# A change to a kernel

A Trainium2 kernel in raw Bass. Each change is traced through the code before it is run; then its result is given, and at the end why.

## The inputs

From the reference program:

~~~python
D_MODEL = 1024
BATCH = 1
SEQ = 256
DEPTH = 2
CHUNK = 64
N_A_LAYERS = DEPTH // 2
N_B_LAYERS = DEPTH - N_A_LAYERS
EPS = 1e-6
MA_HEADS = 8
MA_QK = 64
MA_V = D_MODEL // MA_HEADS
MA_CONV = 4
MA_QK_COLS = 2 * MA_HEADS * MA_QK
MA_PROJ = MA_QK_COLS + 2 * D_MODEL + 2 * MA_HEADS
SB_HEADS = 16
SB_DIM = D_MODEL // SB_HEADS
SB_BLOCK = 128
PEER_HEADS = 8
PEER_NKEYS = 128
PEER_EXPERTS = PEER_NKEYS * PEER_NKEYS
PEER_QDIM = 256
PEER_TOPK = 16
PEER_BLOCK = 128
N_EVEN = (DEPTH + 1) // 2
N_ODD = DEPTH // 2
DIFF_HEADS = 4
DIFF_QK_DIM = 64
DIFF_V_DIM = 2 * DIFF_QK_DIM
ATTN_Q_BLOCK = 128
MOBA_HEADS = 4
MOBA_HEAD_DIM = 128
MOBA_BLOCK = 256
MOBA_TOPK = 3
MOBA_Q_CHUNK = 64
DIFF_QK_W = DIFF_HEADS * 2 * DIFF_QK_DIM
DIFF_V_W = DIFF_HEADS * DIFF_V_DIM
MOBA_W = MOBA_HEADS * MOBA_HEAD_DIM
HY_IN_W = 2 * DIFF_QK_W + DIFF_V_W + 3 * MOBA_W
HY_MIX_W = DIFF_V_W + MOBA_W
GLA_HEADS = 4
GLA_K_W = D_MODEL // 2
GLA_V_W = D_MODEL
GLA_DK = GLA_K_W // GLA_HEADS
LN_EPS = 1e-5
def setup_inputs(seed=0):
    out = dict(first_inputs(seed))
    for name, value in second_inputs(seed + 1).items():
        if name != "x":
            out[name + "_2"] = value
    return out
def setup_inputs(seed=0):
    import zlib
    import numpy as np
    out = dict(_drawn_inputs(seed))
    spreads = {}
    factors = {'ada_b': 3.009,
     'norm_mix_g': 5.918,
     'norm_ffn_g': 4.028,
     'ma_hnorm_g': 7.322,
     'kv_ada_b': 8.0,
     'kv_norm_g': 7.892,
     'k_norm_g': 8.0,
     'sb_q_norm_g': 8.0,
     'diff_lambda_2': 2.998,
     'diff_subln_2': 30.19,
     'gla_b_gate_2': 8.0,
     'gla_norm_2': 26.594}
    for name, (base, spread) in spreads.items():
        noise = np.random.default_rng([zlib.crc32(name.encode()), seed]).standard_normal(out[name].shape)
        drawn = base * np.exp(spread * noise) if base else spread * noise
        out[name] = jnp.asarray(drawn.astype(out[name].dtype))
    for name, factor in factors.items():
        out[name] = (out[name] * factor).astype(out[name].dtype)
    return out
~~~

## The kernel

This version passes the check below. Parts that the changes do not touch are left out, as marked.

~~~python
import math
import numpy as np
import concourse.bass as bass
from concourse import mybir
from concourse.alu_op_type import AluOpType as ALU
from contextlib import ExitStack
D = 1024
T = 256
TB = T // 128
RING = 4
SPLITS = 3
EPS = 1e-6
LN_EPS = 1e-5
ALPHA = 4.0 ** 0.25
HIDE = 1e30
# ... lines 16 to 24 stand in the diff
for _name, _pattern, _n in SEGMENTS:
    FIRST[_name] = len(POS)
    BOUNDS.append((_pattern, len(KINDS), len(KINDS) + len(_pattern) * _n))
    for _kind in _pattern * _n:
        (POS if _kind == "s" else ADA_POS).append(len(KINDS))
        KINDS.append(_kind)
ADA_ROWS = len(ADA_POS) // 8
SPLIT_TURNS = (0, 1, 2, 4, 5, 6, 7, 8)
# ... lines 33 to 39 stand in the diff
EARLY = 51
EXP_AT = 14
def slot(pos):
    return pos % RING
def full(pos):
    return 16 * (pos // RING + 1)
def stride(positions, first, step, times):
    d = positions[first + step] - positions[first]
    assert d % RING == 0 and all(positions[first + step * i] == positions[first] + d * i for i in range(times))
    return d
def build(nc, io, out):
# ... lines 51 to 57 left out
    with ctx:
# ... lines 59 to 62 left out
        ring = sbuf("weight_ring", [128, RING, D])
# ... lines 64 to 66 left out
        stat = sbuf("stat", [128, 256])
# ... lines 68 to 73 left out
        ROUTE, EDGE = T * 128, T * 128 + 768 + D
        arena = sbuf("arena", [128, EDGE])
        ps = ctx.enter_context(nc.psum_tensor("ps", [128, 8, 512], fp32))
        edge_a, edge_b = arena[:, ROUTE:ROUTE + 768], arena[:, ROUTE + 768:EDGE]
        rows = arena[:, 0:3 * D].rearrange("p (r n) -> p r n", r=3)
# ... lines 79 to 98 left out
        class Chain:
            def __init__(self, eng, name):
                self.eng, self.sem, self.n = eng, sem(name), 0
            def __call__(self, *instructions):
# ... lines 103 to 105 left out
                self.eng.wait_ge(self.sem, self.n)
        after_dve = Chain(dve, "dve_step_done")
        after_act = Chain(act, "act_step_done")
        tile_full = [sem(f"tile_full{s}") for s in range(RING)]
# ... lines 110 to 122 left out
        rows_in = sem("rows_in")
        x_half = sem("x_first_half_ready")
        x_ready = sem("x_ready")
        x_affine = sem("x_affine_ready")
# ... lines 127 to 133 left out
        turned = sem("turned")
        turned_out = sem("turned_out")
        high_ready = sem("weight_high_ready")
        split_ready = sem("weight_split_ready")
# ... lines 138 to 145 left out
        def passes(out_, stationary, moving, start, stop):
            order = ((HIGH, HIGH), (HIGH, REST), (REST, HIGH))
            for n, (s_part, m_part) in enumerate(order):
# ... lines 149 to 157 stand in the diff
            if n >= SPLITS:
                act.wait_ge(tiles_used, i * step + (n - SPLITS + 1))
            act.activation(wsplit[:, n % SPLITS, HIGH, :], ring[:, slot(POS[n]), :], ACT.Copy).then_inc(high_ready, 1)
        def highs_act(n0, count):
            for n in range(n0, n0 + count):
                high(n)
        def rest(eng, n, i=0, step=1):
            eng.wait_ge(high_ready, i * step + (n + 1))
            w = wsplit[:, n % SPLITS]
# ... lines 167 to 174 stand in the diff
            if turn is not None and c in (0, 4, 6):
                pe.wait_ge(x_split_ready, 4 * SPLIT_TURNS.index(turn) + {0: 2, 4: 3, 6: 4}[c])
        def lin_rows(n0, bank, turn=None, tail=False, split=None, split0=0, between=None, rows_of=lambda part, c: hTsplit[:, part, c, :]):
            def tile(c, tb):
                if tb in (None, 0):
                    pe.wait_ge(split_ready, n0 + c + 1)
                w = wsplit[:, (n0 + c) % SPLITS]
                for b in range(TB) if tb is None else (tb,):
# ... lines 183 to 186 left out
            for c in range(8 - SPLITS if tail else 8):
                chunk_split(turn, c)
                if split is not None:
                    pe.wait_ge(split, split0 + c + 1)
                tile(c, None).then_inc(tiles_used, 1)
                if between is not None:
                    between(c)
            if tail:
                for c in range(8 - SPLITS, 8):
                    if split is not None:
# ... lines 197 to 201 left out
        def lin_cols(n, dst, i=0, step=1, turn=None, split=None):
            pe.wait_ge(split_ready, i * step + (n + 1))
# ... lines 204 to 214 left out
        def gate_w_dve(n, src):
            dve.wait_ge(gate_w_high, n + 1)
            dve.tensor_tensor(gate_w(REST), src, gate_w(HIGH).bitcast(fp32), ALU.subtract).then_inc(gate_w_ready, 1)
# ... lines 218 to 222 left out
        def hold_pe(times, bank):
            for _ in range(times):
                pe.transpose(ps[:, bank, 0:128], ident[:], ident[:])
        def turn_pe(n, src):
            for g in range(4):
# ... lines 228 to 238 left out
                mm.then_inc(turned, 1)
# ... lines 240 to 245 left out
        def turn_act(n):
            high = hTsplit[:, HIGH]
            for tb in range(TB):
                act.wait_ge(turned, 4 * n + 2 * tb + 1)
                act.activation(half_of(high, tb), ps[:, 4 + tb, :].rearrange("p (q t) -> p q t", q=4), ACT.Copy).then_inc(turned_out, 1)
            act.wait_ge(turned, 4 * n + 4)
# ... lines 252 to 262 left out
        def norm_turn_pe(n, src=tok):
            ahead, ahead_bank, between, behind, bank = HOLDS.get(n, (0,) * 5)
            for g in range(4):
# ... lines 266 to 277 left out
                mm.then_inc(turned, 1)
            hold_pe(behind, bank)
        def half_out_act(n, tb, scale, bias, normed):
            act.wait_ge(turned, 4 * n + 2 * tb + 1)
# ... lines 282 to 284 left out
        def pairs_out_act(n, scale, bias, normed):
            act.wait_ge(turned, 4 * n + 4)
            for c in range(4, 8):
                step = act.activation(normed[:, c].rearrange("p (b t) -> p b t", b=2), ps[:, 5:8:2, 128 * (c - 4):128 * (c - 4) + 128], ACT.Identity,
                                      scale=scale[:, c:c + 1], bias=bias[:, c:c + 1])
# ... lines 290 to 309 left out
        def norm_turn_dve(n, normed):
            for tb in range(TB):
                half_high_dve(n, tb, normed)
                half_rest_dve(n, tb, normed)
# ... lines 314 to 320 stand in the diff
            pairs_split_dve(n, normed)
        def turned_all(n):
            pe.wait_ge(turned_out, 4 * n + 4)
        ss = stat[:, 0:2]
        var = stat[:, 2:4]
        std = stat[:, 4:6]
        rstd = stat[:, 6:8]
        def sqrt_table_act():
            act.activation(stat[:, 8:9], ident[:, 0:1], ACT.Sqrt)
        def rms_act(k, n0=None):
# ... lines 331 to 338 left out
            if n0 is not None:
                high(n0)
            square(0)
            if n0 is not None:
# ... lines 343 to 367 left out
        def residual_dve(k, gate_k, gate, done_tiles, n0, rms=None, bank=0):
            rows_done(k, 0, done_tiles)
# ... lines 370 to 376 stand in the diff
            if rms is not None:
                rms_var_dve(rms, 0)
            add_dve(1)
            if rms is not None:
# ... lines 381 to 383 left out
        def ln_act(k, n0=None, turn=None, normed=None, beside=None):
# ... lines 385 to 388 left out
            if turn is None:
# ... lines 390 to 401 left out
            if beside is not None:
                beside()
            half_out_act(turn, 1, *columns, normed)
            pairs_out_act(turn, *columns, normed)
        bn = stat[:, 16:40].rearrange("p (a b c) -> p a b c", a=2, b=2)
        agg = stat[:, 40:44].rearrange("p (a b) -> p a b", a=2)
        def ln_sum_dve(k, tb, done_tiles, bank=0):
# ... lines 409 to 422 left out
        def layer_norm_dve(k, done_tiles, turn, normed, bank=0):
# ... lines 424 to 426 left out
            ln_sum_dve(k, 1, done_tiles, bank)
# ... lines 428 to 441 stand in the diff
                ln_sum_dve(k, tb, done_tiles)
                ln_var_dve(k, tb)
                after_dve(dve.scalar_tensor_tensor(out=x[:, tb], in0=x[:, tb], scalar=agg[:, tb, 0:1], in1=rows[:, 0], op0=ALU.subtract, op1=ALU.mult))
                ln_rstd_dve(k, tb)
                dve.scalar_tensor_tensor(out=x[:, tb], in0=x[:, tb], scalar=rstd[:, tb:tb + 1], in1=rows[:, 1],
                                         op0=ALU.mult, op1=ALU.add).then_inc(x_ready if tb else x_half, 1)
        def rests_dve(n0):
            for n in (n0 + 1, n0 + 2):
                rest(dve, n)
        c_col = stat[:, 64:72]
        silu_c = stat[:, 72:80]
        ones_col = stat[:, 80:81]
        def ada_dve(a, acc, i=0, rows=1, positions=ADA_POS):
            c = a % 8
            d = stride(positions, a, 8 * rows, 2) if not isinstance(i, int) else 0
            dve.wait_ge(tile_full[slot(positions[a])], i * (16 * d // RING) + full(positions[a]))
            w = ring[:, slot(positions[a]), :]
            if c == 0:
                dve.tensor_scalar(acc, w, silu_c[:, 0:1], None, ALU.mult).then_inc(ada_used, 1)
            else:
                dve.wait_ge(ada_used, i * (8 * rows) + a)
                dve.scalar_tensor_tensor(out=acc, in0=w, scalar=silu_c[:, c:c + 1], in1=acc, op0=ALU.mult, op1=ALU.add).then_inc(ada_used, 1)
# ... lines 464 to 474 left out
        def scale_dve(norm):
            k, _, scale = NORMS[norm]
            dve.wait_ge(mod_ready, scale + 1)
# ... lines 478 to 490 left out
        def split_wait(n0, p, i):
            pe.wait_ge(split_ready, i * (2 * PAIRS) + (n0 + p + 1))
        def dense_pe(n0, n, jbefore, turn_n):
            def up(j, p, i, wait, turn=None):
                split_wait(n0, p, i)
                if wait:
                    pe.wait_ge(activated_ready, i * PAIRS + (jbefore + j - 2))
# ... lines 498 to 503 left out
            def down(j, p, i, start, stop, tb=None):
                if tb in (None, 0):
                    split_wait(n0, p, i)
                    pe.wait_ge(hidden_ready, i * PAIRS + (jbefore + j + 1))
# ... lines 508 to 529 left out
        def dense_act(n0, n, jbefore, func):
            def split_high(p, i):
                high(n0 + p, i, 2 * PAIRS)
            def activate(j, p, i, wait):
                act.wait_ge(tiles_used, i * (2 * PAIRS) + (n0 + p + 1))
                if wait:
                    act.wait_ge(hidden_ready, i * PAIRS + (jbefore + j - 2))
                act.activation(activated[:, j % 3, :], ps[:, 4 + j % 3, 0:T], func).then_inc(activated_ready, 1)
# ... lines 538 to 550 left out
            for k in range(n - 2 - PAIRS, n - 2):
                activate(k + 2, 2 * k + 2, 0, True)
# ... lines 553 to 559 stand in the diff
                a = activated[:, j % 3, :]
                dve.wait_ge(activated_ready, i * PAIRS + (jbefore + j + 1))
                dve.tensor_tensor(a, a, factor(j, i), ALU.mult).then_inc(product_ready, 1)
            def hidden_top(j, p, i, wait):
                dve.wait_ge(product_ready, i * PAIRS + (pbefore + j + 1))
                if wait:
                    dve.wait_ge(tiles_used, i * (2 * PAIRS) + (n0 + p + 1))
                dve.tensor_copy(hidden[:, j % 3, HIGH, :], activated[:, j % 3, :]).then_inc(hidden_high, 1)
            def hidden_rest(j, i):
                dve.wait_ge(hidden_high, i * PAIRS + (jbefore + j + 1))
                dve.tensor_tensor(hidden[:, j % 3, REST, :], activated[:, j % 3, :], hidden[:, j % 3, HIGH, :].bitcast(fp32),
                                  ALU.subtract).then_inc(hidden_ready, 1)
            def step(j, p1, p2, i, wait, ps_=None):
                product(j, i)
                if p1 is not None:
                    split_rest(p1, i)
                hidden_top(j, 2 * j - 3, i, wait)
                if p2 is not None:
                    split_rest(p2, i)
                hidden_rest(j, i)
            step(0, 3, None, 0, False)
# ... lines 581 to 586 stand in the diff
            for k in range(n - 2 - PAIRS, n - 2):
                p1, p2 = 2 * k + 5, 2 * k + 6
                step(k + 2, p1 if p1 < 2 * n else None, p2 if p2 < 2 * n else None, 0, True)
        acts_early = arena[:, 0:EARLY * T].rearrange("p (t j) -> p t j", j=EARLY)
        acts_late = arena[:, EARLY * T:ROUTE].rearrange("p (t j) -> p t j", j=128 - EARLY)
        activated = edge_a.rearrange("p (a t) -> p a t", a=3)
        ml = Place()
        ml_wg, ml_bif, ml_conv_w = ml(8, 16), ml(2, parts=8), ml(8, 4)
# ... lines 595 to 597 left out
        ml_i, ml_f, ml_lnf, ml_F, ml_u, ml_M, ml_sum, ml_nm = (ml(T, parts=8) for _ in range(8))
# ... lines 599 to 606 left out
        ml_acc = ml(2, D)
        ml_rows = nc.dram_tensor("mlstm_m_rows", (8 * T,), fp32).ap()
        ml_par, ml_gates, ml_fabs, ml_exp, ml_ln, ml_M_r, ml_msum, ml_nm_ready, ml_M_out, ml_M_in = (sem("mlstm_" + s) for s in (
# ... lines 610 to 617 left out
        ML_T = FIRST["mlstm"]
        ML_O = FIRST["mlstm_out"]
        QK_BANK = (4, 5, 0, 1, 2, 3, 4, 5)
        def mlstm_pool():
# ... lines 622 to 624 left out
            for dst, src in ((ml_wg, io["ml_wg"]), (ml_bif, io["ml_bif"]), (ml_conv_w, io["ml_conv_w"]), (ml_mask, io["ml_mask"]),
                             (ml_sel, io["ml_sel"]), (ml_pick, io["ml_pick"]), (ml_hnorm, io["ml_hnorm"])):
                pool.dma_start(dst, src).then_inc(ml_par, 16)
# ... lines 628 to 643 stand in the diff
            pe.wait_ge(gate_w_ready, 1)
            for g in range(2):
# ... lines 646 to 650 left out
            for c in range(8):
# ... lines 652 to 655 left out
                lin_cols(ML_T + c, ps[:, QK_BANK[c], 0:T])
# ... lines 657 to 663 left out
            def beside_v(c):
                if c == 1:
                    pe.wait_ge(ml_msum, 1)
# ... lines 667 to 714 left out
            def beside_out(c):
                if c == 1:
                    pe.wait_ge(ml_t1_r, 8)
                    mod_sum_pe(3, ml_acc[:, 1], 0)
# ... lines 719 to 724 left out
                if c == 4:
                    pe.wait_ge(ml_x_r, 6)
                    mod_sum_pe(4, ml_acc[:, 0], 3)
# ... lines 728 to 730 left out
        def mlstm_act():
            rms_act(0)
            act.wait_ge(ml_par, 16 * 7)
            gate_w_act(ml_wg)
            modulated_turn_act(0, "mix0", 1)
            highs_act(ML_T, 3)
            act.wait_ge(ml_fabs, 1)
            act.activation(ml_lnf, ml_lnf, ACT.Exp, scale=-1.0).then_inc(ml_exp, 1)
            act.wait_ge(ml_exp, 1)
            act.activation(ml_lnf, ml_lnf, ACT.Ln, bias=1.0).then_inc(ml_ln, 1)
            act.wait_ge(ml_msum, 1)
            act.activation(ml_nm, ml_sum, ACT.Exp, scale=-1.0).then_inc(ml_nm_ready, 1)
            def tap(c):
                act.wait_ge(tiles_used, ML_T + c + 1)
                act.activation(ml_y[:, c % 2, :], ps[:, QK_BANK[c], 0:T], ACT.Copy, scale=ml_conv_w[:, c, 3:4]).then_inc(ml_tap, 1)
            def silu(c):
                act.wait_ge(ml_conv, c + 1)
# ... lines 748 to 757 left out
            for c in range(8):
                high(ML_T + c + 3)
# ... lines 760 to 764 left out
            highs_act(ML_T + 11, 2)
# ... lines 766 to 768 left out
            def decay(h):
# ... lines 770 to 772 left out
                for at, src, lo, tb in ((0, ml_arg, 0, 0), (128, ml_Mb, 128, 0), (T, ml_arg, 128, 1)):
                    step = act.activation(ml_e[:, h % 2, at:at + 128], src[:, h, lo:lo + 128], ACT.Exp, scale=-1.0, bias=ml_cols[:, tb, h:h + 1])
                step.then_inc(ml_e_r, 1)
            def out_high(h):
                act.wait_ge(ml_x_r, h + 1)
                if h == 3:
                    act.wait_ge(tiles_used, ML_T + 24)
                act.activation(mlstm_out(HIGH, h), ml_x[:, h % 2], ACT.Copy).then_inc(ml_xh, 1)
            def std(group):
                act.wait_ge(ml_var_r, group + 1)
                act.activation(ml_r[:, group], ml_den, ACT.Sqrt).then_inc(ml_std_r, 1)
            highs_act(ML_T + 13, 2)
# ... lines 785 to 795 stand in the diff
                    out_high(1)
                act.wait_ge(tiles_used, ML_T + 16 + h + 1)
                if h >= 2:
                    act.wait_ge(ml_t1_r, h - 1)
                act.activation(ml_th[:, h % 2], ps[:, 6 + h % 2, 0:T], ACT.Tanh, scale=0.5).then_inc(ml_th_r, 1)
# ... lines 801 to 806 left out
                high(ML_T + 19 + h)
# ... lines 808 to 815 left out
        def mlstm_dve():
            dve.wait_ge(silu_c_ready, 1)
            for a in range(12):
                ada_dve(a, ml_acc[:, a // 8])
            for tb in range(TB):
                rms_var_dve(0, tb)
            for tb in range(TB):
                rms_tok_dve(0, tb)
# ... lines 824 to 841 stand in the diff
            after_dve(dve.tensor_tensor(ml_u, ml_i, ml_F, ALU.subtract))
            dve.tensor_tensor_scan(ml_M, ml_zero, ml_u, 0.0, ALU.add, ALU.max).then_inc(ml_M_r, 1)
            dve.wait_ge(ml_M_r, 1)
            dve.tensor_tensor(ml_sum, ml_F, ml_M, ALU.add).then_inc(ml_msum, 1)
            for c in range(8):
                dve.wait_ge(ml_tap, c + 1)
                y, raw = ml_y[:, c % 2, :], ps[:, QK_BANK[c], 0:T]
                for tap in range(1, 4):
                    last = dve.scalar_tensor_tensor(out=y[:, tap:T], in0=raw[:, 0:T - tap], scalar=ml_conv_w[:, c, 3 - tap:4 - tap],
                                                    in1=y[:, tap:T], op0=ALU.mult, op1=ALU.add)
# ... lines 852 to 858 stand in the diff
                dve.wait_ge(ml_sc, h + 1)
                dve.wait_ge(ml_e_r, h + 1)
# ... lines 861 to 868 left out
            def variance(group):
# ... lines 870 to 876 left out
                dve.wait_ge(ml_nm_ready, 1)
                after_dve(dve.tensor_tensor(ml_den, ml_den, ml_nm, ALU.max))
# ... lines 879 to 892 left out
            def two_out(h):
                out(h)
                out(h + 1)
# ... lines 896 to 905 stand in the diff
                ada_dve(a, ml_acc[:, 1])
            rest(dve, ML_T + 17)
            for h in range(8):
                if h == 3:
                    mod_out_dve(2, 3)
                if h < 7:
                    for a in (26 + 2 * h, 27 + 2 * h):
                        ada_dve(a, ml_acc[:, a // 8 % 2])
# ... lines 914 to 918 left out
                rest(dve, ML_T + 18 + h)
# ... lines 920 to 923 left out
            rest(dve, ML_O + 2)
            two_out(2)
            rstd(1)
            rest(dve, ML_O + 3)
            mod_out_dve(3, 0)
            rest(dve, ML_O + 4)
# ... lines 930 to 985 left out
        def peer_pe(l, turn):
            tq, tu, td = FIRST[f"peer{l}q"], FIRST[f"up{l}"], FIRST[f"down{l}"]
# ... lines 988 to 1003 left out
            def up(j):
# ... lines 1005 to 1008 left out
                lin_cols(tu + j, ps[:, 4 + j % 3, 0:T])
# ... lines 1010 to 1028 left out
            for j in range(128):
                up(j)
                if j == 0:
# ... lines 1032 to 1038 stand in the diff
            def down(j, i=0, start=False, stop=False, tb=None):
                if tb in (None, 0):
                    pe.wait_ge(split_ready, i * BODY + (td + j + 1))
                    pe.wait_ge(hidden_ready, i * BODY + (128 * l + j + 1))
                w = wsplit[:, (td + j) % SPLITS]
                for b in range(TB) if tb is None else (tb,):
# ... lines 1045 to 1050 left out
            if l == 0:
                for j in range(128 - SPLITS):
                    down(j, start=j == 0)
                    if j % 16 == 15 and j < 112:
                        mod_sum_pe(6 + j // 16, edge_b, 4)
                    if j == 120:
                        gate_spread_pe(1, 6)
            else:
                for j in range(BODY):
                    down(j, start=j == 0)
                with pe.Fori(1, 5) as i:
                    for k in range(BODY):
# ... lines 1063 to 1072 left out
        def peer_act(l, turn, norm, scaled):
            tq, tu, td = FIRST[f"peer{l}q"], FIRST[f"up{l}"], FIRST[f"down{l}"]
# ... lines 1075 to 1089 left out
            def activate(j):
                act.wait_ge(tiles_used, tu + j + 1)
# ... lines 1092 to 1098 left out
            def hidden_top(j, i=0):
                if not (isinstance(i, int) and j < 3):
                    act.wait_ge(tiles_used, i * BODY + (td + j - 2))
# ... lines 1102 to 1109 left out
            def places_j(q):
# ... lines 1111 to 1117 left out
                act.activation(near, near.bitcast(fp32), ACT.Relu, scale=-1.0, bias=1.0).then_inc(pr_ohj_act, 1)
            def exps():
                act.wait_ge(pr_exp_in, l + 1)
                act.activation(pr_e, pr_e, ACT.Exp).then_inc(pr_exp, 1)
# ... lines 1122 to 1153 left out
        def peer_dve(l, turn):
            tq, tu, td = FIRST[f"peer{l}q"], FIRST[f"up{l}"], FIRST[f"down{l}"]
# ... lines 1156 to 1166 left out
            for s in range(16):
                dve.wait_ge(pr_s_out, 16 * l + s + 1)
                top16(lambda tb: pr_s[:, s % 2, tb], lambda tb: pr_s2[:, tb], lambda tb: pr_val[:, tb, s], lambda tb: pr_idx[:, tb, s])
                dve.memset(stat[:, 253:254], 0.0).then_inc(pr_topped, 1)
            after_dve(dve.tensor_copy(pr_idxf, pr_idx))
            for tb in range(TB):
                v = pr_val[:, tb].rearrange("p (h a) k -> p h a k", a=2)
                for a0, na, nb, at in BLOCKS:
                    last = dve.tensor_tensor(pr_cand[:, tb, :, at:at + na * nb].rearrange("p h (a b) -> p h a b", b=nb),
# ... lines 1176 to 1197 left out
            for n in range(2):
                idx = pr_idxf.rearrange("p t (h a) k -> p t h a k", a=2)[:, :, :, n, :]
                at = pr_halff[:, n].rearrange("p t (h k) -> p t h k", h=8)
                for a in range(16):
                    last = dve.scalar_tensor_tensor(out=pr_eq[:, n, :, a].rearrange("p (t h k) -> p t h k", t=TB, h=8), in0=at, scalar=float(a),
                                                    in1=idx[:, :, :, a].unsqueeze(3).broadcast_to([128, TB, 8, 16]), op0=ALU.is_equal, op1=ALU.mult)
                after_dve(last)
# ... lines 1205 to 1207 left out
            after_dve(dve.reciprocal(pr_sum[:, 1], pr_sum[:, 0]))
            dve.tensor_tensor(g, e, pr_sum[:, 1].unsqueeze(2).broadcast_to([128, 16, 16]), ALU.mult).then_inc(pr_chosen, 1)
# ... lines 1210 to 1217 stand in the diff
                dve.wait_ge(activated_ready, 128 * l + STEP_AT[q])
                early, late = acts_early[:, tokens, :], acts_late[:, tokens, 0:STEP_AT[q] - EARLY]
# ... lines 1220 to 1238 left out
            def down_rest(j, i=0):
                if not (isinstance(i, int) and j < 3):
                    rest(dve, td + j, i, BODY)
                else:
                    dve.wait_ge(pr_routed, STEPS * (l + 1))
                dve.wait_ge(hidden_high, i * BODY + (128 * l + j + 1))
                dve.tensor_tensor(hidden[:, j % 3, REST, :], acts(j, i), hidden[:, j % 3, HIGH, :].bitcast(fp32), ALU.subtract).then_inc(hidden_ready, 1)
                if l == 0 and j % 2 == 1 and j < 114:
                    a = 48 + j // 2
                    if j > 1 and a % 8 == 0:
# ... lines 1249 to 1255 stand in the diff
                if j - 1 in STEP_AT:
                    weigh(with_step(j - 1))
# ... lines 1258 to 1274 left out
            for j in range(3, 3 + (5 - looped) * BODY):
                down_rest(j)
            if looped:
                with dve.Fori(5 - looped, 5) as i:
                    for k in range(BODY):
# ... lines 1280 to 1386 left out
        def sb_act():
# ... lines 1388 to 1419 left out
            act.wait_ge(tiles_used, FIRST["sb_v"] + 8)
# ... lines 1421 to 1425 left out
            for c in range(8):
                act.wait_ge(tiles_used, FIRST["sb_q"] + c + 1)
# ... lines 1428 to 1461 left out
        def sb_dve():
# ... lines 1463 to 1467 left out
            for c in range(8):
# ... lines 1469 to 1472 left out
                for odd in range(2):
                    p = slice(64 * odd, 64 * odd + 64)
                    step = dve.scalar_tensor_tensor(out=sb_keys[p, 2 * c + odd, :], in0=sb_kT[p, c, :], scalar=sb_gg[p, 0:1], in1=r[p], op0=ALU.mult, op1=ALU.mult)
# ... lines 1476 to 1480 left out
            for c in range(8):
                dve.wait_ge(tiles_used, FIRST["sb_v"] + c + 1)
# ... lines 1483 to 1501 left out
            for h in range(16):
                parts(h)
                if h >= 4 and h % 2 == 0:
# ... lines 1505 to 1511 stand in the diff
        hy = Place(2 * D)
# ... lines 1513 to 1526 left out
        HY_T = FIRST["hy"]
# ... lines 1528 to 1659 left out
        def hy_act():
# ... lines 1661 to 1663 left out
            act.activation(hy_l2[:, 2:4], hy_l2[:, 0:2], ACT.Exp).then_inc(hy_lam_r, 1)
# ... lines 1665 to 1670 left out
            def soft(u):
                kind, h, n = UNITS[u]
                scale = 64 ** -0.5 if kind == "d" else 128 ** -0.5
# ... lines 1674 to 1742 left out
        def hy_dve():
# ... lines 1744 to 1754 left out
            def rotated(u):
# ... lines 1756 to 1763 left out
                if kind == "d":
                    dve.tensor_tensor(hy_dq[:, h % 2], hy_t[:, 0, 0], hy_t[:, 1, 0], ALU.add)
                    for m in range(2):
                        p = slice(64 * m, 64 * m + 64)
                        last = dve.tensor_tensor(hy_dk[p, h % 2, m], hy_t[p, 0, 1], hy_t[p, 1, 1], ALU.add)
                else:
                    dve.tensor_tensor(hy_mq[:, h % 2], hy_t[:, 0, 0], hy_t[:, 1, 0], ALU.add)
                    last = dve.tensor_tensor(hy_mk[:, h % 2], hy_t[:, 0, 1], hy_t[:, 1, 1], ALU.add)
                last.then_inc(hy_roped, 1)
                dve.wait_ge(hy_roped, u + 1)
            def maxima(u):
                kind, h, n = UNITS[u]
                scale = 64 ** -0.5 if kind == "d" else 128 ** -0.5
                for m in range(n):
# ... lines 1778 to 1783 left out
                    dve.tensor_scalar(hy_nm[:, b, 2:4], hy_nm[:, b, 0:2], -scale, None, ALU.mult).then_inc(hy_nm_r, 1)
            def weigh(u):
# ... lines 1786 to 1792 left out
                if kind == "d":
                    after_dve(dve.tensor_scalar(hy_r[:, b + 1], hy_r[:, b + 1], neg_lam, None, ALU.mult))
                    after_dve(*[dve.tensor_scalar(hy_u[:, lo:hi], hy_p[:, b + 1, lo:hi], hy_r[:, b + 1, tb:tb + 1], None, ALU.mult) for tb, lo, hi in blocks])
                    for tb, lo, hi in blocks:
                        last = dve.scalar_tensor_tensor(out=hy_w[:, u % 2, lo:hi], in0=hy_p[:, b, lo:hi], scalar=hy_r[:, b, tb:tb + 1],
                                                        in1=hy_u[:, lo:hi], op0=ALU.mult, op1=ALU.add)
                else:
                    for tb, lo, hi in blocks:
                        last = dve.tensor_scalar(hy_w[:, u % 2, lo:hi], hy_p[:, b, lo:hi], hy_r[:, b, tb:tb + 1], None, ALU.mult)
                last.then_inc(hy_w_r, 1)
# ... lines 1803 to 1865 left out
        def ln_pool(k, dst):
            if k:
                pool.wait_ge(x_affine, k)
            else:
                pool.wait_ge(x_ready, 4)
            for r, name in enumerate(("ln_mix_g", "ln_mix_b") if k % 2 == 0 else ("ln_ffn_g", "ln_ffn_b")):
                pool.dma_start(dst[:, r, :], io[name][k // 2, :].partition_broadcast(128)).then_inc(rows_in, 16)
        def mlp_pe(n, turn):
            norm_turn_pe(turn, x)
            dense_pe(FIRST[f"mlp{n}"], 32, 256 + 32 * n, turn)
        def mlp_act(n, turn):
            dense_act(FIRST[f"mlp{n}"], 32, 256 + 32 * n, ACT.Relu)
            if n:
                ln_act(3)
            else:
                ln_act(1, GL_T, 7, gl_normed, gla_gate_act)
# ... lines 1882 to 1889 stand in the diff
                layer_norm_dve(1, FIRST["mlp0"] + 64, 7, gl_normed)
        gl = Place(2 * D, EDGE)
# ... lines 1892 to 1909 left out
        GL_T = FIRST["gla"]
# ... lines 1911 to 1917 left out
        def gla_zero_pool():
            for lvl in range(GLA_LEVELS):
                for n, dst in enumerate((gl_qd, gl_kd)[:2 if lvl < GLA_LEVELS - 1 else 1]):
                    pool.wait_ge(tiles_used, FIRST["mlp0"] + 6 + 6 * lvl + 3 * n)
# ... lines 1922 to 2033 left out
        def gla_act():
# ... lines 2035 to 2042 left out
            def decay(lvl):
# ... lines 2044 to 2048 left out
                act.activation(second, second, ACT.Exp, scale=1.0 / 16).then_inc(gl_e, 1)
            def col_out(c):
                act.wait_ge(tiles_used, GL_C + c + 1)
                if c < 4:
                    dst, scale = gl_r[:, c], 1.0
                elif c % 2 == 0:
                    dst, scale = gl_q[:, (c - 4) // 2], 128 ** -0.5
                else:
                    dst, scale = gl_k[:, (c - 4) // 2], 1.0
                act.activation(dst, ps[:, 4 + c % 2, 0:T], ACT.Copy, scale=scale).then_inc(gl_cols, 1)
# ... lines 2059 to 2119 left out
        def gla_dve():
# ... lines 2121 to 2127 left out
            for h in range(4):
                dve.wait_ge(gl_gd, h // 2 + 1)
                last = dve.tensor_scalar(gl_g[:, h], ps[:, 6 + h // 2, T * (h % 2):T * (h % 2) + T], gl_bg[:, h:h + 1], None, ALU.add)
# ... lines 2131 to 2136 left out
            for h in range(4):
                last = dve.tensor_tensor_scan(gl_b[:, h], gl_one, gl_g[:, h], 0.0, ALU.mult, ALU.add)
# ... lines 2139 to 2148 left out
            def decayed(pair, lvl):
                at = slice(2 * T * pair, 2 * T * pair + 2 * T)
                dve.wait_ge(gl_e, lvl + 1)
                if lvl < GLA_LEVELS - 1:
                    k = gla_halves(lvl, gl_kd[:, lvl, at])[0]
                    last = dve.tensor_tensor(k, k, gla_halves(lvl, gla_flat(gl_k)[:, at])[0], ALU.mult)
                q = gla_halves(lvl, gl_qd[:, lvl, at])[1]
                last = dve.tensor_tensor(q, q, gla_halves(lvl, gla_flat(gl_q)[:, at])[1], ALU.mult)
                if lvl == GLA_LEVELS - 1:
                    last.then_inc(gl_qk_r, 1)
# ... lines 2159 to 2210 left out
            def out(h):
# ... lines 2212 to 2214 left out
                for a in range(2):
                    r = gl_r[:, 2 * h + a]
                    last = dve.scalar_tensor_tensor(out=r, in0=r, scalar=gl_norm[:, a:a + 1], in1=ps[:, bank, at:at + T], op0=ALU.mult, op1=ALU.mult)
                last.then_inc(ml_x_r, 1)
# ... lines 2219 to 2257 left out
        def _(eng):
            eng.dma_start(x[:], io["x"]).then_inc(x_in, 16)
            eng.dma_start(c_col, io["c"]).then_inc(c_in, 16)
            for s in range(RING):
                eng.dma_start(ring[:, s, :], io["stream"][s]).then_inc(tile_full[s], 16)
            def refill(pos, i, s_step, a_step, step):
                if KINDS[pos] == "s":
                    eng.wait_ge(split_ready, i * s_step + (POS.index(pos) + 1))
                else:
                    eng.wait_ge(ada_used, i * a_step + (ADA_POS.index(pos) + 1))
                src = io["stream"][pos + RING] if isinstance(i, int) else \
                    io["stream"][bass.ds(i * step + (pos + RING), 1), :, :].rearrange("a p n -> p (a n)")
                eng.dma_start(ring[:, slot(pos), :], src).then_inc(tile_full[slot(pos)], 16)
            for pattern, lo, hi in BOUNDS:
                period = math.lcm(len(pattern), RING)
                hi = min(hi, len(KINDS) - RING)
                times = (hi - lo) // period
# ... lines 2275 to 2280 left out
            for tb in range(TB):
                eng.wait_ge(x_ready if tb else x_half, 8)
                eng.dma_start(out.rearrange("b (a p) n -> p (b a) n", p=128)[:, tb], x[:, tb]).then_inc(out_done, 16)
            eng.wait_ge(out_done, 16 * TB)
        @block.gpsimd
        def _(eng):
            eng.memset(ones_col, 1.0).then_inc(ones_set, 1)
            eng.dma_start(ident[:], io["ident"]).then_inc(consts_in, 16)
            eng.dma_start(iota[:], io["iota"]).then_inc(consts_in, 16)
            eng.dma_start(mods[:], io["mods"]).then_inc(mods_in, 16)
            eng.dma_start(gains[:], io["gains"]).then_inc(mods_in, 16)
            eng.dma_start(ln_cols[:], io["ln_columns"]).then_inc(mods_in, 16)
# ... lines 2293 to 2308 left out
        def _(eng):
            eng.wait_ge(consts_in, 32)
# ... lines 2311 to 2319 left out
        def _(eng):
            eng.wait_ge(c_in, 16)
            eng.activation(silu_c, c_col, ACT.Silu).then_inc(silu_c_ready, 1)
            eng.wait_ge(x_in, 16)
            eng.wait_ge(consts_in, 32)
# ... lines 2325 to 2333 left out
        def _(eng):
            eng.wait_ge(consts_in, 32)
            eng.wait_ge(x_in, 16)
# ... lines 2337 to 2362 left out
def constants():
# ... lines 2364 to 2367 left out
    blank, full = np.zeros((128, 128), bool), np.ones((128, 128), bool)
# ... lines 2369 to 2447 left out
~~~

## The check

Each version is built for the chip and then run in the instruction-level simulator with its race detector on. The run must end, and the outputs must be finite and agree with the reference within bounds. A version can fail by a data race, a semaphore race, a deadlock, NaN or inf, wrong values, a read of memory that it has not written, or a refusal by the build. The simulator fills memory that was never written with NaN and refuses most reads of bytes that still belong to an earlier tile. The race detector takes semaphore waits and drains, with what follows from them, as order. Queue order serves between TensorE's matmuls and transposes, except in the row-tile case below; on another engine it does not order a compute instruction's write after an earlier compute instruction's read, whatever the distance. It also counts as data races, when nothing orders them, two engines on one PSUM bank and 32-partition quadrant, reads included; two matmuls from different row tiles of one tiling mode into one bank and quadrant; and two Pool instructions in which different Q7 cores both read or both write the same 16 partitions, the cores being counted from each operand's start partition. A wait on an engine's compute instruction covers its earlier compute instructions. Most reads of SBUF or PSUM bytes last written under another tensor's name are refused, padding included.

## Change 1, to the kernel above

~~~diff
--- before.py
+++ after.py
@@ -16,9 +16,9 @@
 LAMBDA_INIT = 0.2
 GLA_LEVELS = 8
 SEGMENTS = [("ada", "a", 16), ("mlstm", "s", 8), ("mlstm_v", "sa", 8), ("mlstm_o", "saa", 8), ("mlstm_out", "s", 8),
-            ("peer0q", "s", 16), ("up0", "s", 40), ("up0_ada", "sa", 8), ("up0_end", "s", 80), ("down0", "ssa", 56), ("down0_end", "s", 16),
+            ("peer0q", "s", 16), ("up0", "s", 28), ("up0_ada", "ssa", 8), ("up0_end", "s", 84), ("down0", "ssa", 56), ("down0_end", "s", 16),
             ("sb", "s", 8), ("sb_v", "s", 8), ("sb_q", "s", 8), ("sb_out", "s", 8),
-            ("peer1q", "s", 16), ("up1", "s", 40), ("up1_ada", "sa", 8), ("up1_end", "s", 80), ("down1", "s", 128),
+            ("peer1q", "s", 16), ("up1", "s", 28), ("up1_ada", "ssa", 8), ("up1_end", "s", 84), ("down1", "s", 128),
             ("hy", "s", 32), ("mlp0", "s", 64), ("gla", "s", 32), ("mlp1", "s", 64)]
 FIRST = {}
 POS, ADA_POS, KINDS, BOUNDS = [], [], [], []
@@ -33,7 +33,7 @@
 NORMS = {"mix0": (0, 0, 1), "ffn0": (1, 3, 4), "kv": (2, 8, 9), "mix1": (3, 6, 7), "ffn1": (4, 11, 12)}
 LN_TURNS = {6: 0, 7: 1, 8: 2}
 GATE_ROW = (2, 5, 10, 13)
-HEAD, BODY = 40, 24
+HEAD, BODY = 28, 24
 STEP_AT = [j for j in range(52, 125) if (j - 52) % 8 != 7]
 STEPS_BY = [sum(at <= j for at in STEP_AT) for j in range(128)]
 FIRST_STEP = STEP_AT[0]
@@ -149,9 +149,8 @@
                 mm = pe.matmul(out_, stationary(s_part), moving(m_part), start=start and n == 0, stop=stop and n == 2,
                                skip_group_check=True)
             return mm
-        def refilled(eng, n):
-            pos = POS[n - 1] + RING
-            eng.wait_ge(tile_full[slot(pos)], full(pos))
+        def splits_until(eng, n):
+            eng.wait_ge(split_ready, n)
         def high(n, i=0, step=1):
             d = stride(POS, n, step, 2) if not isinstance(i, int) else 0
             act.wait_ge(tile_full[slot(POS[n])], i * (16 * d // RING) + full(POS[n]))
@@ -167,8 +166,7 @@
             eng.tensor_tensor(w[:, REST, :], ring[:, slot(POS[n]), :], w[:, HIGH, :].bitcast(fp32), ALU.subtract).then_inc(split_ready, 1)
         def rests_pool(n0, count):
             if n0:
-                pool.wait_ge(split_ready, n0)
-                refilled(pool, n0)
+                splits_until(pool, n0)
             for n in range(n0, n0 + count):
                 rest(pool, n)
         def chunk_split(turn, c):
@@ -314,7 +312,7 @@
             pairs_split_dve(n, normed)
         def ln_turn_dve(n, normed, n0):
             half_rest_dve(n, 0, normed)
-            refilled(dve, n0)
+            splits_until(dve, n0)
             rest(dve, n0)
             half_high_dve(n, 1, normed)
             half_rest_dve(n, 1, normed)
@@ -370,7 +368,7 @@
             dve.wait_ge(gate_ready, gate_k + 1)
             after_dve(gated_dve(0, gate, bank))
             add_dve(0)
-            refilled(dve, n0)
+            splits_until(dve, n0)
             rest(dve, n0)
             rows_done(k, 1, done_tiles)
             after_dve(gated_dve(1, gate, bank))
@@ -428,14 +426,22 @@
             ln_var_dve(k, 1)
             half_high_dve(turn, 0, normed)
             ln_unit_dve(k, 1)
+        def affine_steps_dve(k, turn):
+            def times(tb):
+                if tb == 0:
+                    dve.wait_ge(turned, 4 * turn + 4)
+                    dve.wait_ge(rows_in, 16 * 2 * (k + 1))
+                after_dve(dve.tensor_tensor(x[:, tb], x[:, tb], rows[:, 0], ALU.mult))
+            def plus(tb):
+                after_dve(dve.tensor_tensor(x[:, tb], x[:, tb], rows[:, 1], ALU.add))
+                if tb:
+                    dve.memset(stat[:, 252:253], 0.0).then_inc(x_affine, 1)
+            return times, plus
         def affine_dve(k, turn):
-            dve.wait_ge(turned, 4 * turn + 4)
-            dve.wait_ge(rows_in, 16 * 2 * (k + 1))
-            after_dve(*[dve.tensor_tensor(x[:, tb], x[:, tb], rows[:, 0], ALU.mult) for tb in range(TB)])
+            times, plus = affine_steps_dve(k, turn)
             for tb in range(TB):
-                last = dve.tensor_tensor(x[:, tb], x[:, tb], rows[:, 1], ALU.add)
-            after_dve(last)
-            dve.memset(stat[:, 252:253], 0.0).then_inc(x_affine, 1)
+                times(tb)
+                plus(tb)
         def last_norm_dve(k, done_tiles):
             dve.wait_ge(rows_in, 16 * 2 * (k + 1))
             for tb in range(TB):
@@ -553,7 +559,7 @@
                 for p in (2 * k + 5, 2 * k + 6):
                     if p < 2 * n:
                         split_high(p, 0)
-        def dense_dve(n0, n, jbefore, pbefore, factor):
+        def dense_dve(n0, n, jbefore, pbefore, factor, beside):
             def split_rest(p, i):
                 rest(dve, n0 + p, i, 2 * PAIRS)
             def product(j, i):
@@ -581,6 +587,8 @@
             step(1, 4, None, 0, False)
             for k in range(PAIRS):
                 step(k + 2, 2 * k + 5, 2 * k + 6, 0, k >= 1)
+                if beside[k] is not None:
+                    beside[k]()
             with dve.Fori(1, (n - 2) // PAIRS - 1) as i:
                 for k in range(PAIRS):
                     step(k + 2, 2 * k + 5, 2 * k + 6, i, True)
@@ -628,16 +636,13 @@
             rests_pool(ML_T, 3)
             pool.wait_ge(ml_M_r, 1)
             pool.dma_start(ml_rows.rearrange("(h t) -> h t", t=T), ml_M).then_inc(ml_M_out, 16)
-            for n in range(ML_T + 3, ML_T + 5):
-                rest(pool, n)
             pool.wait_ge(ml_M_out, 16)
             pool.dma_start(ml_Mb.rearrange("p h t -> p (h t)"), ml_rows.partition_broadcast(128)).then_inc(ml_M_in, 16)
-            for n in range(ML_T + 5, ML_T + 10):
-                rest(pool, n)
         def mlstm_pe():
             pe.wait_ge(ones_set, 1)
             mod_sum_pe(0, ml_acc[:, 0], 0)
             norm_turn_pe(0)
+            hold_pe(10, 2)
             mod_sum_pe(1, ml_acc[:, 1], 1)
             hold_pe(24, 2)
             pe.wait_ge(ml_par, 16 * 7)
@@ -785,11 +790,10 @@
             decay(0)
             highs_act(ML_T + 15, 2)
             decay(1)
-            highs_act(ML_T + 17, 1)
             act.wait_ge(tiles_used, ML_T + 16)
             for tb in range(TB):
                 act.activation(ml_v[:, tb], ps[:, 2 * tb:2 * tb + 2, :].rearrange("p a b -> p (a b)"), ACT.Copy).then_inc(ml_v_r, 1)
-            highs_act(ML_T + 18, 1)
+            highs_act(ML_T + 17, 2)
             for h in range(8):
                 if h == 7:
                     out_high(0)
@@ -824,18 +828,20 @@
             for a in range(12, 16):
                 ada_dve(a, ml_acc[:, a // 8])
             dve.wait_ge(mods_in, 16 * 3)
+            dve.wait_ge(ml_par, 16 * 7)
+            gate_w_dve(0, ml_wg)
             mod_out_dve(0, 0)
             mod_out_dve(1, 1)
             scale_dve("mix0")
             norm_turn_dve(0, normed_low)
-            dve.wait_ge(ml_par, 16 * 7)
-            gate_w_dve(0, ml_wg)
             dve.wait_ge(ml_gates, 1)
             dve.wait_ge(ml_ones_set, 3)
             after_dve(dve.tensor_scalar(ml_i, ps[0:8, 2, 0:T], ml_bif[:, 0:1], None, ALU.add))
             after_dve(dve.tensor_scalar(ml_f, ps[0:8, 3, 0:T], ml_bif[:, 1:2], None, ALU.add))
             dve.scalar_tensor_tensor(out=ml_lnf, in0=ml_f, scalar=-1.0, in1=ml_f, op0=ALU.mult, op1=ALU.max).then_inc(ml_fabs, 1)
             after_dve(dve.tensor_scalar(ml_hnorm, ml_hnorm, 0.5, None, ALU.mult))
+            splits_until(dve, ML_T + 3)
+            rest(dve, ML_T + 3)
             dve.wait_ge(ml_ln, 1)
             after_dve(dve.scalar_tensor_tensor(out=ml_f, in0=ml_f, scalar=0.0, in1=ml_lnf, op0=ALU.min, op1=ALU.subtract))
             after_dve(dve.tensor_tensor_scan(ml_F, ml_one, ml_f, 0.0, ALU.mult, ALU.add))
@@ -852,7 +858,9 @@
                     if tap < 3:
                         after_dve(last)
                 last.then_inc(ml_conv, 1)
-            ada_dve(16, ml_acc[:, 0])
+                rest(dve, ML_T + c + 4)
+                if c == 5:
+                    ada_dve(16, ml_acc[:, 0])
             dve.wait_ge(ml_M_in, 16)
             dve.tensor_tensor(ml_arg, ml_Mb, ml_mask.unsqueeze(1).broadcast_to([128, 8, T]), ALU.add).then_inc(ml_arg_r, 1)
             def weigh(h):
@@ -896,10 +904,11 @@
                 out_rest(h)
                 out_rest(h + 1)
             ada_dve(17, ml_acc[:, 0])
-            refilled(dve, ML_T + 10)
-            for c in range(2, 8):
+            for c in range(4, 8):
                 rest(dve, ML_T + 8 + c)
-                ada_dve(16 + c, ml_acc[:, 0])
+                ada_dve(14 + c, ml_acc[:, 0])
+            for a in (22, 23):
+                ada_dve(a, ml_acc[:, 0])
             weigh(0)
             rest(dve, ML_T + 16)
             for a in (24, 25):
@@ -1032,7 +1041,7 @@
                     score(15)
                 if j == HEAD + 2:
                     places_turned()
-                if j == HEAD + 9:
+                if j == HEAD + 17:
                     mod_sum_pe(13 if l else 5, edge_b, 7)
                 if j in STEP_AT:
                     routing(with_step(j))
@@ -1210,8 +1219,8 @@
             row = 13 if l else 5
             def up_rest(j):
                 rest(dve, tu + j)
-                if HEAD <= j < HEAD + 8:
-                    ada_dve((104 if l else 40) + j - HEAD, edge_b)
+                if HEAD <= j < HEAD + 16 and (j - HEAD) % 2:
+                    ada_dve((104 if l else 40) + (j - HEAD) // 2, edge_b)
             def weigh(q):
                 g, tokens = step_weights(q), slice(STEP * q, STEP * q + STEP)
                 dve.wait_ge(pr_built, STEPS * l + q + 1)
@@ -1249,7 +1258,7 @@
                         mod_out_dve(5 + j // 16, 4)
                     if j < 112:
                         ada_dve(a, edge_b)
-            refilled(dve, tu + HEAD)
+            splits_until(dve, tu + HEAD)
             up_rest(HEAD)
             up_rest(HEAD + 1)
             for j in range(HEAD, 129):
@@ -1505,7 +1514,7 @@
                     out_rest(h // 2 - 2)
             out_rest(6)
             out_rest(7)
-            refilled(dve, FIRST["sb_out"] + 3)
+            splits_until(dve, FIRST["sb_out"] + 3)
             for n in range(3, 8):
                 rest(dve, FIRST["sb_out"] + n)
             residual_dve(2, 2, sb_gate, FIRST["sb_out"] + 8, FIRST["peer1q"], 3)
@@ -1882,8 +1891,9 @@
         def mlp_dve(n, turn):
             ln_turn_dve(turn, normed_tok, FIRST[f"mlp{n}"])
             rests_dve(FIRST[f"mlp{n}"])
-            affine_dve(2 * n, turn)
-            dense_dve(FIRST[f"mlp{n}"], 32, 256 + 32 * n, 32 * n, lambda j, i: activated[:, j % 3, :])
+            times, plus = affine_steps_dve(2 * n, turn)
+            dense_dve(FIRST[f"mlp{n}"], 32, 256 + 32 * n, 32 * n, lambda j, i: activated[:, j % 3, :],
+                      (None, None, lambda: times(0), lambda: plus(0), lambda: times(1), lambda: plus(1)))
             if n:
                 last_norm_dve(3, FIRST["mlp1"] + 64)
             else:
~~~

### Trace

1. The diff in order.
   - SEGMENTS: `up0`/`up1` go 40/16/80 to 28 + `"ssa"`×8 + 84. The ring order changes.
   - `HEAD` 40 to 28.
   - `refilled` (waits on `tile_full`) becomes `splits_until` (waits on `split_ready`), also in `rests_pool`, `ln_turn_dve` and `residual_dve`.
   - `affine_dve` is split into `times`/`plus`, touching `x`, `rows`, `x_affine`.
   - `dense_dve` gains `beside`, called after each of the first PAIRS steps.
   - `mlstm_pool` loses the rests of ML_T+3 to ML_T+9.
   - `mlstm_pe` gains `hold_pe(10, 2)` on bank 2.
   - `mlstm_act`: `highs_act` for +17 moves behind the `ml_v` copies.
   - `mlstm_dve`: `gate_w_dve` moves up; `rest(dve, ML_T + 3)` is new before the `ml_ln` wait; rests +4 to +11 enter the conv loop; `ada_dve(16)` moves to c == 5; the later rest and ada loop is rearranged.
   - `peer_pe`: the row sum moves to HEAD+17. `peer_dve`: ada after every odd rest.
   - `sb_dve` and `mlp_dve`: call changes.

2. Segment sums. 28 + 16 + 84 = 128 `s` tiles, with 8 `a` tiles as before. `up0` starts at position 16+8+16+24+8+16 = 88, `up0_ada` at 116, `up0_end` at 140, and `down0` at 224, as with 40/16/80. The `"ssa"` period is lcm(3, 4) = 12, twice in 24 positions, so slots repeat. Ada indices for l = 0 run 40 + (j-28)//2 for odd offsets 1 to 15, giving 40 to 47. That matches 16+8+16 = 40 `a` tiles before it, and each comes after the second `s` of its triple. The counts hold.

3. `splits_until`. Does losing the `tile_full` wait lose the data order for the ring? `rest` waits `high_ready` n+1, and `high` on ACT waits `tile_full[slot(POS[n])]` before it increments, so the ring read stays ordered. The `split_ready` wait at n orders the new engine's increment behind the previous engine's n increments. This closes by those lines.

4. Which rests exist in the mLSTM part? `FIRST["mlstm"]` is 0, since only `a` tiles precede, so ML_T = 0. Pool does 0, 1, 2. DVE does 3, then c+4 for c = 0..7 (4 to 11), then 8+c for c = 4..7 (12 to 15), then 16. Each occurs once, so the coverage of rests 0 to 16 is complete.

5. Ring order of the v part. With s8 at p, s9 is p+2, a16 p+1, a17 p+3, s11 p+6. Rest 11 needs the refill after p+2, which queues behind the refill of p+1, needing a16. `ada_dve(16)` runs at c == 5, before rest 11 at c == 7. Rest 12 at p+8 needs a17, issued before it. Rest 13 at p+10 needs a18 at p+5, issued after rest 12. Rest 15 at p+14 needs a20 at p+9, issued after rest 14. Rest 16 at p+16 needs a21, issued after rest 15. No cycle arises in the refills.

6. The new early rest. DVE issues in order:
   - `...op1=ALU.max).then_inc(ml_fabs, 1)`
   - `after_dve(...ml_hnorm...)`
   - `splits_until(dve, ML_T + 3)`, which waits `split_ready` ≥ 3
   - `rest(dve, ML_T + 3)`, which starts with `eng.wait_ge(high_ready, i * step + (n + 1))`, that is `high_ready` ≥ 4
   - only then `dve.wait_ge(ml_ln, 1)`, the scans, and `ml_sum ... .then_inc(ml_msum, 1)`.

   Can `high_ready` reach 4 at that point? The value 3 for `split_ready` is met by Pool's rests 0 to 2 after `highs_act(ML_T, 3)`.

7. ACT's side. `mlstm_act` issues `highs_act(ML_T, 3)`, which brings `high_ready` to 3. It then waits `ml_fabs` (met by DVE), does Exp, waits `ml_exp`, does Ln with `then_inc(ml_ln, 1)`, and meets `act.wait_ge(ml_msum, 1)`. Only afterwards comes `for c in range(8): high(ML_T + c + 3)`, whose c = 0 trip is high(3), the fourth increment.

8. Could another line supply the fourth high earlier? `rms_act(0)` has `n0=None`, so its `high(n0)` does not run. `modulated_turn_act(0, "mix0", 1)` stands before `highs_act(ML_T, 3)` and its body is left out. A high issued there would be a duplicate of a tile that the list 0-2, 3-10, 11-12, 13-14, 15-16, 17-18 already covers once, and would break the `n + 1` counting used by every `rest`. The increments of `high_ready` printed are in `high`, on ACT. The diff touches neither the `ml_msum` wait nor the loop's start.

9. Could `ml_msum` rise without DVE passing the rest? Its printed increment is on the DVE `tensor_tensor` of `ml_F` and `ml_M`, later in the same stream. DVE waits block its queue; the Trainium skill's PSUM page describes VectorE and ScalarE queues as strict FIFO. So DVE holds at `high_ready` ≥ 4 with the value at 3, and ACT holds at `ml_msum` ≥ 1 with the value at 0. In the earlier version rest 3 was on Pool behind `ml_M_r`, so DVE reached `ml_msum` freely. The cycle has two members and no timing in it.

10. Remaining places. `gate_w_dve` moved up needs `gate_w_high`. ACT issues `gate_w_act(ml_wg)` before `modulated_turn_act`, after `rms_act(0)`, and DVE's rms work is already issued, so this closes. `hold_pe(10, 2)` writes bank 2 before `ml_gates` fills it on the same TensorE queue. The `affine` split waits `turned` and `rows_in` in `times(0)`, and each x block's add follows its multiply through `after_dve`; `x_affine` rises after the last add. The `peer` sum at HEAD+17 = 45 follows the last ada at j = 43; the place of DVE's matching `mod_out_dve(row, ...)` is left out.

11. Weighing. Step 9 is certain on every schedule and stands near the kernel's start, ahead of the peer and MLP changes. Before it the moved accesses are ordered by the printed waits. The forecast is that the run stops with DVE waiting for the fourth high split and ACT waiting for `ml_msum`, a deadlock.

Verdict before the run: it deadlocks (chance of passing: 3 in 100).

### Result

The version deadlocked.

~~~text
DeadlockException: Deadlock detected!
simulate(): machine quiescent with 54 timeline(s) still parked — deadlock:
  core 0 I-1600: parked on SemWait { wait: SyncWait { sync_type: semaphore, id: 147, ant_name: Some("mlstm_m_ready"), wait_mode: sem_ge_imm, wait_value: Some(1), wait_reg: None }, receive_overhead_ns: 8 }
  core 0 I-18701: parked on SemWait { wait: SyncWait { sync_type: semaphore, id: 148, ant_name: Some("mlstm_m_sum_ready"), wait_mode: sem_ge_imm, wait_value: Some(1), wait_reg: None }, receive_overhead_ns: 8 }
  core 0 I-2115: parked on SemWait { wait: SyncWait { sync_type: semaphore, id: 133, ant_name: Some("weight_split_ready"), wait_mode: sem_ge_imm, wait_value: Some(4), wait_reg: None }, receive_overhead_ns: 29 }
[cut]
~~~

## Trying a fix

Steps 6 to 9 found it: `mlstm_m_sum_ready` at 1 is ACT's `ml_msum` wait, `mlstm_m_ready` at 1 lies behind the same DVE hold, and `weight_split_ready` at 4 needs rest 3. The message is cut. Moving only DVE's rest keeps ACT's order and Pool relieved.

~~~diff
--- before.py
+++ after.py
@@ -841,6 +841,4 @@
             dve.scalar_tensor_tensor(out=ml_lnf, in0=ml_f, scalar=-1.0, in1=ml_f, op0=ALU.mult, op1=ALU.max).then_inc(ml_fabs, 1)
             after_dve(dve.tensor_scalar(ml_hnorm, ml_hnorm, 0.5, None, ALU.mult))
-            splits_until(dve, ML_T + 3)
-            rest(dve, ML_T + 3)
             dve.wait_ge(ml_ln, 1)
             after_dve(dve.scalar_tensor_tensor(out=ml_f, in0=ml_f, scalar=0.0, in1=ml_lnf, op0=ALU.min, op1=ALU.subtract))
@@ -850,4 +848,6 @@
             dve.wait_ge(ml_M_r, 1)
             dve.tensor_tensor(ml_sum, ml_F, ml_M, ALU.add).then_inc(ml_msum, 1)
+            splits_until(dve, ML_T + 3)
+            rest(dve, ML_T + 3)
             for c in range(8):
                 dve.wait_ge(ml_tap, c + 1)
~~~

DVE now raises `ml_msum` before it needs the fourth high split, so ACT can reach `high(ML_T + 3)` once the first tile is used. Rest 3 still precedes rest 4, and no tensor or semaphore count changes. The hidden risks are the left-out place of `mod_out_dve` in `peer_dve` against the sum at HEAD+17, and the extra holds on bank 2. Passing is more likely than not. Chance of passing: 77 in 100.

The patched version passed the check.

The run confirms that the patched order ends with right values in the simulator; the patched version was not run on a chip. The patch cures the fault. It gives up rest 3 as work for DVE during the `ml_ln` wait, and keeps rests 3 to 9, which the change took from Pool, on DVE. The forecast's risks at HEAD+17 and bank 2 rested on left-out lines and did not show. No hunk was tested alone.

## Why change 1 failed

The deciding rule comes from the code: a wait holds everything later in its engine's stream, so two engines that each wait for a later increment of the other never go on. Before the change rest 3 ran on Pool after `ml_M_r`, and DVE reached `ml_msum` without waiting on `high_ready`, so ACT's wait was safe. A chip would hang on the same waits (not run).

The trace in hindsight. The forecast was right, and steps 6 to 9 decided it. The parked wait on `mlstm_m_sum_ready` fits ACT's side, though the message names no engine; the DVE side is read from the code and borne out by the patched version, which moves only DVE's `splits_until` and rest 3.

Step 1 is false in "called after each of the first PAIRS steps": steps 0 and 1 come before the loop, so `beside` belongs to steps 2 to PAIRS + 1, and its first two entries are None.

Step 8 leaned on the left-out body of `modulated_turn_act`; the deadlock bears out that no early fourth high was there. Step 10 also leaned on left-out lines, for `gate_w_high` and `mod_out_dve(row, ...)`. The patched version keeps those places unchanged, so they cause no failure in the simulator. The recounted ring positions in steps 2 and 5 hold.

To carry over. When a step is moved ahead of an increment, in its own engine's stream or in another's, list the waits inside it and check that the producer of each does not wait, earlier in its own stream, for that increment, either directly or through another engine.
